# A change to a kernel

A Trainium2 kernel in raw Bass. Each change is traced through the code before it is run; then its result is given, and at the end why.

## The inputs

From the reference program:

~~~python
D_MODEL = 1024
BATCH = 1
SEQ = 512
DEPTH = 1
DEC_BATCH = 8
DEC_SEQ = 1
PAST_LEN = 1024
PAGE_SIZE = 128
MIX_WIDTH = D_MODEL
MLA_WIDTH = D_MODEL // 2
POOL_WIDTH = MIX_WIDTH - MLA_WIDTH
MLA_HEADS = 4
V_HEAD = MLA_WIDTH // MLA_HEADS
QK_NOPE = 128
QK_ROPE = 64
Q_LORA = 384
KV_LORA = 256
MLA_SCALE = (QK_NOPE + QK_ROPE) ** -0.5
Q_BLOCK = 128
POOL_WINDOWS = (2, 4, 8, 16)
POOL_GROUPS = len(POOL_WINDOWS)
POOL_GROUP_W = POOL_WIDTH // POOL_GROUPS
POOL_STATE = max(POOL_WINDOWS) - 1
N_MEM = 256
MEM_HEADS = 4
MEM_HEAD_DIM = D_MODEL // MEM_HEADS
MEM_SCALE = MEM_HEAD_DIM ** -0.5
D_FF = -(-8 * D_MODEL // (3 * 256)) * 256
IN_WIDTH = Q_LORA + KV_LORA + QK_ROPE + POOL_WIDTH
ROPE_THETA = 10000.0
EPS = 1e-6
kernel_name = "hymba_mla_pool_memxattn_step"
~~~

The reference program's inputs, by name, type and shape:

~~~text
x_prompt: float32 [1, 512, 1024]
x_sample: float32 [8, 1, 1024]
mem_prompt: float32 [1, 256, 1024]
cache_kv_latent: float32 [1, 80, 128, 256]
cache_k_rope: float32 [1, 80, 128, 64]
cache_pool: float32 [1, 8, 15, 512]
cache_mem_k: float32 [1, 8, 256, 4, 256]
cache_mem_v: float32 [1, 8, 256, 4, 256]
page_table: int32 [8, 8]
norm_mix: float32 [1, 1024]
w_in: float32 [1, 1024, 1216]
q_norm: float32 [1, 384]
w_uq: float32 [1, 384, 768]
kv_norm: float32 [1, 256]
w_uk: float32 [1, 256, 4, 128]
w_uv: float32 [1, 256, 4, 128]
w_pool: float32 [1, 4, 128, 128]
pool_scale: float32 [1, 512]
w_out: float32 [1, 1024, 1024]
norm_x: float32 [1, 1024]
mem_norm: float32 [1, 1024]
w_xq: float32 [1, 1024, 1024]
w_mk: float32 [1, 1024, 1024]
w_mv: float32 [1, 1024, 1024]
w_xo: float32 [1, 1024, 1024]
norm_ffn: float32 [1, 1024]
w_gate: float32 [1, 1024, 2816]
w_up: float32 [1, 1024, 2816]
w_down: float32 [1, 2816, 1024]
norm_final: float32 [1024]
~~~

## The kernel

This version passes the check below. Parts that the changes do not touch are left out, as marked.

~~~python
from contextlib import ExitStack
import numpy as np
import concourse.bass as bass
from concourse import mybir
F32 = mybir.dt.float32
F32R = mybir.dt.float32r
I32 = mybir.dt.int32
U32 = mybir.dt.uint32
ALU = mybir.AluOpType
ACT = mybir.ActivationFunctionType
AX = mybir.AxisListType.X
P = 128
# ... lines 13 to 15 left out
NB = 8
# ... lines 17 to 20 left out
NH = 4
# ... lines 22 to 41 left out
SQ = 32
# ... lines 43 to 86 left out
        self.at = {k: n for n, k in enumerate(keys)}
# ... lines 88 to 92 left out
def bank_order():
# ... lines 94 to 117 left out
    o += [("qls",), ("qd",)]
# ... lines 119 to 280 left out
def build(nc, a, consts, outs):
# ... lines 282 to 285 left out
    with ctx:
# ... lines 287 to 294 left out
        def at(name, shape, dt, offset):
            return nc.alloc_sbuf_tensor_at(name, [P] + shape, dt, offset=offset)
# ... lines 297 to 312 left out
        o_rstd = where["at"]
# ... lines 314 to 359 left out
        wukT = keep("wukT", [NH, KVL])
        o_cq = take(6 * RB)
        cqg_hi = at("cqg_hi", [3, T], F32R, o_cq)
        cqg_lo = at("cqg_lo", [3, T], F32R, o_cq + 3 * RB)
        PB = 10 * P * 4
        PT_hi = [at(f"PT_hi{i}", [10, P], F32R, o) for i, o in enumerate((o_wuk, o_rstd))]
        PT_lo = [at(f"PT_lo{i}", [10, P], F32R, o_wuk + PB * (i + 1)) for i in range(2)]
        o_ring = take(20480)
        x_nat = at("x_nat", [5, D], F32, o_ring)
        up = at("up", [4, NST + T], F32, o_ring)
        ws1 = at("ws1", [NST + T], F32, o_ring + 8576)
        ws2 = at("ws2", [NST + T], F32, o_ring + 10720)
        pm = [at(f"pm{i}", [T], F32, o_ring + 12864 + i * RB) for i in range(2)]
        v_hi = at("v_hi", [4, PW], F32R, o_ring)
        v_lo = at("v_lo", [4, PW], F32R, o_ring + 8192)
        prob = [at(f"prob{i}", [(i + 1) * P], F32, o) for i, o in
                enumerate((o_tmp + 1024, o_tmp + 1536, o_ring + 16384, o_ring + 17920))]
        o_ol = take(4 * RB)
        cq = at("cq", [3, T], F32, o_ol)
        qx = at("qx", [2, T], F32, o_ol)
        krx = at("krx", [T], F32, o_ol + 3 * RB)
        inv_diag = [at(f"inv_diag{i}", [P], F32, o_tmp + o) for i, o in enumerate((0, 512, 3584))] + [perm]
        kn_hi = at("kn_hi", [NH, TP], F32R, b0)
        kn_lo = at("kn_lo", [NH, TP], F32R, b0 + 8192)
        qr = at("qr", [NH, T], F32R, b0 + 16384)
        o_b3 = b0 + 16384 + 4 * RB
        pm_hi = [A_hi[:, 4 + g, :] for g in range(4)]
        pm_lo = [A_lo[:, 4 + g, :] for g in range(4)]
        wuk_raw = at("wuk_raw", [2, NH * NOPE], F32, a0)
        gains = at("gains", [P], F32, a0 + 4096)
        x_sq = at("x_sq", [4, D], F32, a0 + KD * RB)
        x_sq2 = at("x_sq2", [D], F32, a0 + 4 * RB)
        cp_nat = at("cp_nat", [PW], F32, a0 + 4096 + 512)
        c_nat = at("c_nat", [4, KVL], F32, a0 + KD * RB)
        kr_nat = at("kr_nat", [4, RP], F32, a0 + KD * RB + 4096)
        smp_nat = at("smp_nat", [KVL + RP], F32, a0 + KD * RB + 5120)
        us_nat = at("us_nat", [PW], F32, a0)
        ut_nat = at("ut_nat", [PW], F32, a0 + 2048)
# ... lines 398 to 403 stand in the diff
        cp_T = at("cp_T", [4, NB * NST], F32, o_pool)
        copies = at("copies", [P // SQ, P // SQ, SQ], F32, o_pool + TPP * RP * 4)
        CB, RPB = TPP * KVL * 4, TPP * RP * 4
        take(2 * RPB)
        c_at = [g0, g0 + CB, o_ol, o_b3, o_cq, o_ring, o_ring + CB, o_rstd]
        r_at = [g0 + 2 * CB, o_rstd + PB, o_pool + RPB, o_pool, o_cq + CB, o_cq + CB + RPB, o_ring + 2 * CB, o_wuk]
        past_c = [at(f"past_c{b}", [TPP, KVL], F32, c_at[b]) for b in range(NB)]
        past_r = [at(f"past_r{b}", [TPP, RP], F32, r_at[b]) for b in range(NB)]
        turned_c = at("turned_c", [2, TPP, KVL // SQ, SQ], F32, b0)
        turned_r = at("turned_r", [2, TPP, RP // SQ, SQ], F32, b0 + 2 * CB)
        o_s = b0 + 2 * (CB + RPB)
        S = at("S", [TPP, SQ], F32, o_s)
        own_nat = at("own_nat", [KVL], F32, o_s + 1024)
        PT = at("PT", [TPP, NB, NH], F32, o_s + 2048)
        S_part = [at(f"S_part{i}", [TPP * SQ], F32, o_keys + 1024 * i) for i in range(2)]
        o_rows = at("o_rows", [KVL], F32, o_keys + 2048)
        PS = TPP * SQ + NH
        P_pad = at("P_pad", [NB * PS], F32, b0)
        ols_hi = at("ols_hi", [2, NH, NB], F32R, o_s + 3072)
        ols_lo = at("ols_lo", [2, NH, NB], F32R, o_s + 3328)
        qrs = at("qrs", [NB, NH], F32, take(128))
        qs = at("qs", [NH, NB], F32, take(128))
        g_end = where["at"]
        where["at"] = g0
        q_hi = keep("q_hi", [KD, TP], F32R)
        q_lo = keep("q_lo", [KD, TP], F32R)
        m_nat = at("m_nat", [2, D], F32, g0)
        m_sq = at("m_sq", [2, D], F32, g0 + 8192)
        m_diag = at("m_diag", [2, P], F32, o_tmp)
        mT_hi = keep("mT_hi", [KD, NMEM], F32R)
        mT_lo = keep("mT_lo", [KD, NMEM], F32R)
        o_kv = take(3 * 8192)
        kv_at = [o_kv + 8192 * i for i in range(3)] + [a0 + 4 * RB * i for i in range(4)] + [b0 + 16384, g0, g0 + 16384]
        kv_slot = [at(f"kv_slot{i}", [2, D], F32, o) for i, o in enumerate(kv_at)]
        mv_hi = at("mv_hi", [2, 2, MD], F32R, o_kv)
        mv_lo = at("mv_lo", [2, 2, MD], F32R, o_kv + 4096)
        PTc_hi = at("PTc_hi", [2, TP], F32R, o_kv + 8192)
        PTc_lo = at("PTc_lo", [2, TP], F32R, o_kv + 12288)
# ... lines 442 to 446 left out
        q_nat = at("q_nat", [2, MD], F32, o_rstd)
        prod = at("prod", [MD], F32, o_rstd + 6144)
# ... lines 449 to 461 left out
        q_by = [at(f"q_by{i}", [2, MD], F32, o) for i, o in enumerate((o_rstd + 2048, o_rstd + 4096, o_tmp, take(2048)))]
# ... lines 463 to 521 left out
        q_zero = sem("q_zero")
        q_built = sem("q_built")
# ... lines 524 to 530 left out
        inv_placed = sem("inv_placed")
# ... lines 532 to 563 left out
        def pt_parts(i):
            cut = [(0, min(i + 1, 3), slice(i, i + 3 * min(i, 2) + 1, 3))]
            return cut + [(3, 4, slice(7, 8))] if i == 3 else cut
        def gain(row):
            return gT[:, row:row + 1]
        def full(eng, key):
            eng.wait_ge(bank_full[BANK[key] % RING], fill_count[key])
            return bank(key)
# ... lines 572 to 591 left out
        def freed(eng, key):
            if key[0] == "xt":
                copied(eng, key[1])
            elif key[0] in BY_LOW:
                eng.wait_ge(lo, SPLIT[key] + 1)
            elif key[0] in BY_REST:
                eng.wait_ge(rest_lo, REST[key] + 1)
            elif key[0] in BY_VALUE:
                eng.wait_ge(val, VAL[BY_VALUE[key[0]](*key[1:])] + 1)
            elif key[0] == "sc":
                eng.wait_ge(part_set, key[1] + 1)
            elif key[0] == "sx":
                eng.wait_ge(sig_set, 2 * key[1] + 1)
            else:
                eng.wait_ge(bank_free[BANK[key] % RING], free_count[key])
        def frees(ins, key):
            assert key in free_count
            ins.then_inc(bank_free[BANK[key] % RING], 1)
# ... lines 610 to 655 left out
        def used(eng, s):
# ... lines 657 to 662 left out
            elif s >= S_FFN:
                j, i = divmod(s - S_FFN, 2)
                full(eng, ("gu"[i], j, 1))
            elif s >= S_XO:
                full(eng, ("xo", s - S_XO, 1))
            elif s >= S_MEM:
# ... lines 669 to 673 left out
            elif s >= S_XQ:
                full(eng, ("xq", s - S_XQ, 1))
            elif s >= S_OUT:
                full(eng, ("o", OUT_ORDER[s - S_OUT], 1))
            elif S_OUT0 <= s < S_UVS:
                full(eng, ("o", s - S_OUT0, 0))
            elif s >= S_UK:
# ... lines 681 to 701 left out
        def pair_free(eng, q):
            if q >= NPAIR:
                eng.wait_ge(product, q - NPAIR + 1)
            elif PAIR_AT[q] < 6:
# ... lines 706 to 708 left out
        def home_free(eng, s):
# ... lines 710 to 712 left out
            elif s >= SPL:
# ... lines 714 to 742 left out
        def _(sp):
            def load_w(s):
                if S_DOWN <= s < S_DOWN + 2:
                    sp.wait_ge(piece_lo, PIECE["B22", NF - 2] + 1)
                elif S_DOWN + 2 <= s < S_DOWN + 4:
                    sp.wait_ge(piece_lo, PIECE["B22", NF - 1] + 1)
                elif s >= RAW:
# ... lines 750 to 757 left out
            for i in (0, 1):
                half = slice(i * 512, (i + 1) * 512)
# ... lines 760 to 772 left out
            for i in range(NPG):
                rows = slice(i * P // NPG, (i + 1) * P // NPG)
# ... lines 775 to 784 left out
            for s in range(S_OUT + 3, S_XQ + 2):
# ... lines 786 to 789 left out
                elif s < S_OUT + 8:
# ... lines 791 to 797 left out
            for i in range(2, len(MEM_TILES) + 2):
# ... lines 799 to 805 left out
                elif i in (9, 10, 11):
                    spent(sp, 8, 1)
                    load_kv(NB + i - 8)
                elif i in (12, 13):
                    full(sp, ("cs", 1, 1))
                    load_kv(NB + i - 8)
                elif i in (14, 15):
                    sp.wait_ge(v_used, i - 13)
                    load_kv(NB + i - 8)
            def load_b(j):
                if j == J0 + 1:
                    sp.wait_ge(w_lo, 2 * S_DOWN)
                elif j > J0 + 1:
# ... lines 819 to 841 left out
        def _(gp):
# ... lines 843 to 849 left out
            def squares(norm, src, chunks, at_, acc=acc, sq=sq):
                prev = {"nkv": None, "nq": "nkv", "nx": "nq", "nf": "nx"}[norm]
                chunks = list(chunks)
                for c in chunks:
                    for f in (0, 1):
# ... lines 855 to 861 left out
                        else:
                            step(gp.tensor_tensor(sq[:, :], x, x, ALU.mult))
                            ins = gp.tensor_tensor(acc[:, c0:c1], acc[:, c0:c1], sq[:, :], ALU.add)
# ... lines 865 to 877 left out
            gp.memset(q_diag[:, :], 0.0).then_inc(q_zero, 1)
            gp.wait_ge(q_zero, 1)
            gp.memset(place[:, :], 0.0).then_inc(q_zero, 1)
            gp.wait_ge(q_zero, 2)
            squares("nkv", "ckv", range(2), lambda c: cT[:, c, :])
            gp.wait_ge(ids_in, 16 * NPG)
            gp.wait_ge(rope_in, 16 * 3)
            gp.tensor_scalar(row_ids[:, :], page_ids[:, :], float(PAGE // TPP), row_in_page[:, 0:1],
                             ALU.mult, ALU.add).then_inc(rows_known, 1)
            gp.wait_ge(rows_known, 1)
            for n, g in enumerate((3, 2, 1, 0)):
                gp.wait_ge(val, VAL["up", g, 1] + 1)
                win, width = WINDOWS[g], NST + T
                src, made = up[:, g, :], pm[n % 2]
                for lvl in range(g + 1):
                    d = 1 << lvl
                    dst = (ws1, ws2)[(g - lvl) % 2]
                    step(gp.tensor_tensor(dst[:, 2 * d - 1:width], src[:, 2 * d - 1:width], src[:, d - 1:width - d], ALU.add))
                    src = dst
                x, ws = up[:, g, NST:width], ws1[:, NST:width]
                first, last = slice(0, win - 1), slice(TP, T)
                few, sample = sq[:, 0:win - 1], sq[:, 16:16 + NB]
                if n == 0:
                    gp.wait_ge(old_set, 4)
                if n >= 2:
                    gp.wait_ge(lo, SPLIT["pm", g + 2] + 1)
                step(gp.tensor_scalar(made[:, :], x[:, :], -float(win), 0.0, ALU.mult, ALU.add))
                step(gp.tensor_scalar(few, ws[:, first], float(win), 0.0, ALU.mult, ALU.add))
                step(gp.tensor_tensor(few, few, rcnt[:, g, first], ALU.mult))
                step(gp.tensor_tensor(sample, ps_[:, g, :], x[:, last], ALU.add))
                step(gp.tensor_tensor(made[:, first], made[:, first], few, ALU.add))
                step(gp.tensor_tensor(made[:, last], made[:, last], sample, ALU.add))
                gp.tensor_tensor(made[:, win - 1:TP], made[:, win - 1:TP], ws[:, win - 1:TP], ALU.add).then_inc(pm_made, 1)
                gp.wait_ge(pm_made, n + 1)
            squares("nq", "cq", range(KQ), lambda c: cq[:, c, :])
            c_rows = a["cache_kv_latent"][0].rearrange("n (p j) r -> (n p) (j r)", j=TPP)
            r_rows = a["cache_k_rope"][0].rearrange("n (p j) r -> (n p) (j r)", j=TPP)
            def gather(b):
                if b == 0:
# ... lines 917 to 922 stand in the diff
                    full(gp, ("in", 9, 1))
                elif b == 4:
                    gp.wait_ge(pv_done, NH)
                elif b >= 5:
                    gp.wait_ge(val, VAL["turned", b - 4] + 1)
                for dst, src in ((past_c[b], c_rows), (past_r[b], r_rows)):
                    n = src.shape[1]
                    gp.indirect_dma_start(dst.rearrange("p j r -> p (j r)") , None, src[:, :],
                                          bass.IndirectOffsetOnAxis(row_ids[:, :][:, b:b + 1], 0)).then_inc(c_in[b], 16)
            for n, (h, i) in enumerate(units()):
                gp.wait_ge(val, VAL["rs", h, i] + 1)
                if h:
                    full(gp, ("pt", h - 1, i))
                elif i < 2:
                    own_value = VAL["qr", 1, 1] + 1
                    gp.wait_ge(val, own_value)
                elif i == 2:
                    gp.wait_ge(rest_left, REST["v", 3] + 1)
                else:
                    full(gp, ("rotq", 1, 1))
# ... lines 943 to 948 stand in the diff
            gp.memset(P_pad[:, :], 0.0).then_inc(pad_set, 1)
            gp.wait_ge(past_mixed, 1)
            gp.wait_ge(val, VAL["memn",] + 1)
            for t in (0, 1):
                gp.tensor_scalar(m_diag[:, t, :], ident[:, :], mem_ss[:, 2 + t:3 + t], 0.0, ALU.mult, ALU.add).then_inc(mem_placed, 1)
            gp.wait_ge(val, VAL["xo1", OUT_ORDER[-1], 1] + 1)
            squares("nx", "xo1", range(KD), lambda c: xT[:, c, :], accx, sqx)
            for g, halves in enumerate(SPREADS):
                if g == 3:
                    full(gp, ("ssq", "nx"))
                    gp.memset(Pv_pad[:, :], 0.0).then_inc(vpad_set, 1)
                for i, members in enumerate(halves):
                    n = 2 * g + i
                    for h, _ in members:
                        gp.wait_ge(q_out[h], 16)
                    if n >= QBUF:
                        gp.wait_ge(q_spent, n - QBUF + 1)
                    (h0, b0_), (h1, b1_) = members[0], members[-1]
                    rows = q_rows[h0:h0 + 1, b0_:b1_ + 1, :] if h0 == h1 else q_rows[h0:h1 + 1, b0_:b0_ + 1, :]
                    gp.dma_start(q_by[n % QBUF][:, 0:len(members), :], rows.rearrange("h b d -> (h b) d").unsqueeze(0)
                                 .to_broadcast([P, len(members), MD])).then_inc(q_in[n % QBUF], 16)
            squares("nf", "xo2", range(KD), lambda c: xT[:, c, :])
        @block.scalar
        def _(act):
            splits = [0]
            def split_w(s):
                if s >= NSLOT:
                    return
                raw_loaded(act, s)
                home_free(act, s)
                for c0, c1 in pieces(s):
                    act.activation(whi[:, home(s), c0:c1], raw(s)[:, c0:c1], ACT.Copy).then_inc(w_hi, 1)
            def high(key, dst, src, scale=1.0):
                assert SPLIT[key] == splits[0], key
                splits[0] += 1
                act.activation(dst, src, ACT.Copy, scale=scale).then_inc(hi, 1)
            def after(key):
                act.wait_ge(val, VAL[key] + 1)
            def stage(key, dst, src):
                frees(act.activation(dst, src, ACT.Copy), key)
            def query_rows(h):
# ... lines 990 to 992 left out
                frees(act.activation(q_nat[0:NB, h % 2, :], full(act, ("qt", h))[0:NB, 0:MD], ACT.Copy, scale=rx[0:NB, 4:5]),
                      ("qt", h))
                freed(act, ("qt", h))
# ... lines 996 to 1013 left out
            for c in range(KD):
                if c % 2:
# ... lines 1016 to 1018 left out
                    act.activation(xT[:, c, 0:TP], b, ACT.Copy)
# ... lines 1020 to 1035 left out
            def turned_weights():
                for h in range(NH):
                    frees(act.activation(wukT[:, h, :], full(act, ("wuk", h))[:, 0:KVL], ACT.Copy), ("wuk", h))
                act.wait_ge(consts_in, 32)
                act.activation(copies[:, :, :, :], ident[:, :].rearrange("p (k x) -> p k x", x=SQ).unsqueeze(2)
                               .to_broadcast([P, P // SQ, P // SQ, SQ]), ACT.Copy).then_inc(copies_made, 1)
                act.activation(ident_r[:, :], ident[:, :], ACT.Copy).then_inc(mask_made, 1)
                act.activation(mask_r[:, :], mask[:, :], ACT.Copy, scale=1e-8).then_inc(mask_made, 1)
                act.activation(minus_r[:, :], ident[:, :], ACT.Copy, scale=-1.0).then_inc(mask_made, 1)
# ... lines 1045 to 1052 left out
            def rest_high(key, dst, src):
                assert REST[key] == rests[0]
                rests[0] += 1
                act.activation(dst, src, ACT.Copy).then_inc(rest_hi, 1)
            def rest_low(key, dst, src):
                act.wait_ge(rest_left, REST[key] + 1)
                act.activation(dst, src, ACT.Copy).then_inc(rest_lo, 1)
# ... lines 1060 to 1063 left out
            def query_high(h, f):
                c0, c1 = PROMPT[f]
                b = full(act, ("un", h, f))
                if f:
                    act.activation(qs[:, h, :], b[:, TH - NB:TH], ACT.Copy).then_inc(qs_raw, 1)
# ... lines 1069 to 1079 left out
            def rotary_raw(p):
                for f, (c0, c1) in enumerate(HALF):
                    stage(("ur", p, f), qx[:, p, c0:c1], full(act, ("ur", p, f))[:, 0:TH])
            def rotary_high(g):
                for f, (c0, c1) in enumerate(PROMPT):
                    after(("qr", g, f))
                    act.activation(qr[0:RP, 2 * g, c0:c1], qx[0:RP, g, c0:c1], ACT.Copy)
                    high(("qr", g, f), qr[RP:P, 2 * g + 1, c0:c1], qx[RP:P, g, c0:c1])
            for m in range(10):
# ... lines 1089 to 1105 left out
                if m == 8:
                    gained(0)
                    for t in range(4):
                        stage(("ct", t), c_nat[:, t, :], full(act, ("ct", t))[:, 0:KVL])
                    stage(("kt",), kr_nat[:, :, :], full(act, ("kt",))[:, 0:4 * RP].rearrange("p (t r) -> p t r", t=4))
                    stage(("smp",), smp_nat[0:NB, :], full(act, ("smp",))[0:NB, 0:KVL + RP])
                    pooled(0)
                    freed(act, ("ct", 3))
                    act.dma_start(o_kvp[0, 0].rearrange("(t p) r -> p t r", p=P), c_nat[:, :, :]).then_inc(stored, 16)
                    freed(act, ("kt",))
                    act.dma_start(o_krp[0, 0].rearrange("(t p) r -> p t r", p=P), kr_nat[:, :, :]).then_inc(stored, 16)
                    freed(act, ("smp",))
# ... lines 1118 to 1123 left out
            stage(("us",), us_nat[0:NB, :], full(act, ("us",))[0:NB, :])
            stage(("ut",), ut_nat[0:NST, :], full(act, ("ut",))[0:NST, :])
# ... lines 1126 to 1141 left out
            freed(act, ("us",))
            act.dma_start(o_pools[0, :, NST - 1, :], us_nat[0:NB, :]).then_inc(stored, 16)
            freed(act, ("ut",))
            act.dma_start(o_poolp[0, 0], ut_nat[0:NST, :]).then_inc(stored, 16)
            split_w(S_UV)
            act.wait_ge(stored, 16 * 7)
            query_high(0, 0)
            query_high(0, 1)
            query_low(0, 0)
            query_high(1, 0)
            query_low(0, 1)
            rotary_high(0)
            query_high(1, 1)
            query_low(1, 0)
            split_w(S_OUT0)
            query_high(2, 0)
            query_low(1, 1)
            query_high(2, 1)
            query_low(2, 0)
            rotary_high(1)
            query_high(3, 0)
            query_low(2, 1)
            query_high(3, 1)
            query_low(3, 0)
            split_w(S_OUT0 + 1)
            value_high(0)
            query_low(3, 1)
            for t in range(1, 4):
                value_high(t)
                value_low(t - 1)
            value_low(3)
            us = units()
            def exps(n):
                h, i = us[n]
                b = full(act, ("s", h, i))
                after(("negm", h, i))
                frees(act.activation(prob[i][:, :], b[:, 0:(i + 1) * P], ACT.Exp, bias=stat[:, 1, i:i + 1],
                                     scale=q_scale[:, i:i + 1], accum_out=stat[:, 2, i:i + 1]), ("s", h, i))
            def attended(h):
                act.wait_ge(pv_done, h + 1)
                high(("pv", h), A_hi[:, h, 0:TP], accO)
# ... lines 1183 to 1197 stand in the diff
                *most, (j0, j1, rows) = pt_parts(i)
                for k0, k1, r in most:
                    act.activation(PT_hi[h % 2][:, r, :], turned[:, k0:k1, :], ACT.Copy)
                high(("pt", h, i), PT_hi[h % 2][:, rows, :], turned[:, j0:j1, :])
                if n + 3 < len(us):
# ... lines 1203 to 1209 stand in the diff
            for b in range(NB):
                x = full(act, ("sc", b))
                if b >= 2:
                    act.wait_ge(folded, b - 1)
                act.activation(S_part[b % 2][:, :], x[:, 0:TPP * SQ], ACT.Copy).then_inc(part_set, 1)
                if b in (0, 2):
                    split_w(S_OUT0 + 3 + b // 2)
                if b == 5:
                    split_w(S_OUT0 + 5)
                if b == 6:
                    split_w(S_UVS)
            after(("bias",))
            act.activation(S[:, :, :].rearrange("p j t -> p (j t)"), accS, ACT.Exp, bias=srow[:, 5:6], scale=MLA_SCALE,
                           accum_out=srow[:, 6:7]).then_inc(s_exp, 1)
            act.activation(srow[0:SQ, 8:9], srow[0:SQ, 7:8], ACT.Exp, bias=srow[0:SQ, 5:6], scale=MLA_SCALE).then_inc(s_exp, 1)
            high(("ot",), ols_hi[:, :, :, :], full(act, ("ot",))[:, 0:2 * SQ].rearrange("p (r b h) -> p r h b", r=2, b=NB))
            split_w(S_OUT)
            high(("uvs",), A_hi[:, 0:NH, TP:T], full(act, ("uvs",))[:, 0:NH * NB].rearrange("p (h b) -> p h b", h=NH))
            split_w(S_OUT + 1)
            for n, m in enumerate(OUT_ORDER):
                split_w(S_OUT + n + 2)
                if n == MT_AT - 3:
                    act.wait_ge(mem_in, 32)
                    for t in (0, 1):
                        act.activation(m_sq[:, t, :], m_nat[:, t, :], ACT.Square, accum_out=mem_ss[:, t:t + 1]).then_inc(mem_sq, 1)
                for f, (c0, c1) in enumerate(HALF):
                    after(("xo1", m, f))
                    high(("xo1", m, f), B_hi[:, m, c0:c1], xT[:, m, c0:c1], gain(G_X + m))
                if n == MT_AT - 3:
                    roots("mem", mem_ss[:, 2:4])
                if n == MT_AT:
                    for k in range(4):
                        b = full(act, ("mt", k))
                        act.activation(mT_hi[:, 2 * k, :], b[:, 0:NMEM], ACT.Copy, scale=gain(G_MEM + 2 * k))
                        high(("mt", k), mT_hi[:, 2 * k + 1, :], b[:, NMEM:2 * NMEM], gain(G_MEM + 2 * k + 1))
            for m in range(KD):
                split_w(S_XQ + m + 2)
                if m == 0:
# ... lines 1248 to 1265 left out
            def key_tile(j):
                split_next(("mm", j))
                if j >= 4:
                    act.wait_ge(lo, SPLIT["mm", j - 4] + 1)
                    freed(act, ("mn", j // 2 - 2))
                stage(("mm", j), kv_T[:, j % 4, :], full(act, ("mm", j))[:, 0:NMEM])
                freed(act, ("mm", j))
# ... lines 1273 to 1276 left out
            def key_rows(h):
                dst = staged()
                stage(("mn", h), dst, full(act, ("mn", h)).rearrange("p (t c) -> p t c", t=2))
                freed(act, ("mn", h))
                store(o_mk, h)
            def value_tile(h):
# ... lines 1283 to 1287 left out
                act.activation(dst, b, ACT.Copy).then_inc(v_staged, 1)
                if h == 0:
                    spent(act, 7, 1)
                else:
                    freed(act, ("cpv", h - 2, 1)) if h >= 2 else None
# ... lines 1293 to 1295 left out
            def cexps(h):
# ... lines 1297 to 1299 left out
                for ip in (0, 1):
# ... lines 1301 to 1306 left out
                    frees(ins, ("cs", h, ip))
# ... lines 1308 to 1354 left out
            act.activation(co_nat[:, :], accO[:, 0:MD], ACT.Copy).then_inc(co_set, 1)
# ... lines 1356 to 1359 left out
            def piece_high(name, j):
# ... lines 1361 to 1366 left out
                act.activation(pair_hi[PAIR_AT[q % NPAIR]], piece_source(name, j), ACT.Copy).then_inc(piece_hi, 1)
# ... lines 1368 to 1414 left out
            def snapshot(dst, name, j):
                multiplied(act, name, j)
                act.activation(dst, bank(("sx", j))[:, 0:TH], ACT.Copy).then_inc(snap, 1)
# ... lines 1418 to 1480 left out
            for g, ts in enumerate(Y_GROUP):
# ... lines 1482 to 1488 left out
                act.activation(x_rows[:, t, :], x_rows[:, t, :], ACT.Copy, scale=y_rstd[:, t:t + 1]).then_inc(y_act, 1)
# ... lines 1490 to 1493 left out
        def _(dve):
# ... lines 1495 to 1524 left out
            def inverse_rms(norm, width, dst):
                for f, (c0, c1) in enumerate(HALF):
                    b = full(dve, ("ssq", norm, f))
                    value(("ms", norm, f), dve.tensor_scalar(dst[:, c0:c1], b[:, 0:TH], 1.0 / width, EPS, ALU.mult, ALU.add))
                dve.wait_ge(root, ROOTS.index(norm) + 1)
                step(dve.reciprocal(dst[:, :], dst[:, :]))
            def add_residual(key, out_key, m, f):
# ... lines 1532 to 1534 left out
                ins = dve.tensor_tensor(xT[:, m, c0:c1], b[:, 0:TH], xT[:, m, c0:c1], ALU.add)
# ... lines 1536 to 1545 left out
            dve.tensor_reduce(fold[:, :], ident[:, :].rearrange("p (g x) -> p x g", x=SQ), AX, ALU.add).then_inc(fold_set, 1)
# ... lines 1547 to 1573 left out
            dve.tensor_tensor_reduce(x_sq2[:, :], x_nat[:, 2, :], x_nat[:, 2, :], 1.0, 0.0, ALU.mult, ALU.add,
                                     n1[:, 2:3]).then_inc(x_squared, 1)
            dve.wait_ge(x_squared, 5)
            value(("ms", "n1"), dve.tensor_scalar(n1, n1, 1.0 / D, EPS, ALU.mult, ALU.add))
# ... lines 1578 to 1582 left out
            def rope(x, dst, rot_key, f, out_key):
# ... lines 1584 to 1587 left out
                frees(dve.tensor_tensor(tmp[:, 1, :], b[:, 0:TH], rope_s[:, c0:c1], ALU.mult), rot_key)
                freed(dve, rot_key)
                value(out_key, dve.tensor_tensor(dst[:, c0:c1], tmp[:, 0, :], tmp[:, 1, :], ALU.add))
            def evicted(m):
                key = IN_TILES[m]
                for f, (c0, c1) in enumerate(HALF):
                    if key[0] == "cq":
                        dst = cq[:, key[1], c0:c1]
                    elif key[0] == "ckv":
                        dst = cT[:, key[1], c0:c1]
                    elif key[0] == "krx":
# ... lines 1599 to 1611 left out
            for m in range(10):
# ... lines 1613 to 1620 left out
                if m == 3:
                    for g in range(4):
                        win = WINDOWS[g]
                        old = cp_T[:, g, :].rearrange("p (b t) -> p b t", b=NB)[:, :, NST - win + 1:NST]
                        dve.tensor_reduce(ps_[:, g, :], old, AX, ALU.add).then_inc(old_set, 1)
                if m == 4:
# ... lines 1627 to 1635 left out
                    dve.tensor_scalar(n1[0:NB, 4:5], b[0:NB, 4:5], 1.0 / KVL, EPS, ALU.mult, ALU.add).then_inc(n1_set, 1)
                    dve.wait_ge(n1_set, 2)
                    value(("ms", "nkv"), dve.tensor_scalar(n1[:, 0:4], b[:, 0:4], 1.0 / KVL, EPS, ALU.mult, ALU.add))
# ... lines 1639 to 1669 left out
            value(("ms", "nq"), dve.tensor_scalar(rq[:, :], full(dve, ("ssq", "nq"))[:, 0:4 + NB], 1.0 / QL, EPS, ALU.mult, ALU.add))
# ... lines 1671 to 1674 left out
            for g in (0, 1):
                for f in (0, 1):
                    freed(dve, ("ur", g, f))
# ... lines 1678 to 1699 left out
            step(dve.tensor_tensor(cols[:, 0], cols[:, 0], cols[:, 1], ALU.add))
            value(("sprod",), dve.tensor_tensor(cols[:, 0], cols[:, 0], cols[:, 2], ALU.add))
            for r in (0, 1):
                dve.tensor_copy(own_c[:, r], over_heads(cT[:, r, TP:T])).then_inc(own_set, 1)
            dve.wait_ge(q_zero, 2)
# ... lines 1705 to 1714 left out
                                                        ALU.mult, ALU.mult))
            def normalise(n):
                h, i = us[n]
                freed(dve, ("s", h, i))
                value(("rs", h, i), dve.reciprocal(stat[:, 3, i:i + 1], stat[:, 2, i:i + 1]))
            def attended(h):
                dve.wait_ge(pv_done, h + 1)
                low(("pv", h), A_lo[:, h, 0:TP], accO, A_hi[:, h, 0:TP])
            def turn_pages(j0, j1):
                dve.transpose(turned_c[:, 0, j0:j1].rearrange("p j k t -> p (j k t)"),
                              past_c[0][:, j0:j1].rearrange("p j r -> p (j r)"))
            def turn_first(part):
                if part == 0:
                    dve.wait_ge(c_in[0], 32)
                    turn_pages(0, 3)
                elif part == 1:
                    turn_pages(3, 6)
                else:
                    full(dve, ("s", NH - 1, 3))
                    turn_pages(6, 8)
                    value(("turned", 0), dve.transpose(turned_r[:, 0].rearrange("p j k t -> p (j k t)"),
                                                       past_r[0].rearrange("p j r -> p (j r)")))
            maxes(0)
            maxes(1)
            maxes(2)
            normalise(0)
            for n, (h, i) in enumerate(us):
                if n + 1 < len(us):
                    normalise(n + 1)
                if n + 3 < len(us):
                    maxes(n + 3)
                b = full(dve, ("pt", h, i))
                turned = b[:, 0:(i + 1) * P].rearrange("p (j q) -> p j q", j=i + 1)
                *most, (j0, j1, rows) = pt_parts(i)
                dve.wait_ge(hi, SPLIT["pt", h, i] + 1)
                for k0, k1, r in most:
                    rest(PT_lo[h % 2][:, r, :], turned[:, k0:k1, :], PT_hi[h % 2][:, r, :])
# ... lines 1752 to 1758 stand in the diff
                if n == 0:
                    frees(dve.tensor_copy(srow[0:SQ, 7:8], full(dve, ("snew",))[0:SQ, 0:1]), ("snew",))
            attended(NH - 1)
            groups = [slice(SQ * i, SQ * (i + 1)) for i in range(P // SQ)]
            def gather_rows(column):
                for i, g in enumerate(groups):
                    ins = dve.tensor_copy(srow[0:SQ, i:i + 1], srow[g, column:column + 1])
                step(ins)
            def turn(b):
                dve.wait_ge(c_in[b], 32)
                if b >= 2:
                    full(dve, ("sc", b - 2))
                dve.transpose(turned_c[:, b % 2].rearrange("p j k t -> p (j k t)"), past_c[b].rearrange("p j r -> p (j r)"))
                value(("turned", b), dve.transpose(turned_r[:, b % 2].rearrange("p j k t -> p (j k t)"),
                                                   past_r[b].rearrange("p j r -> p (j r)")))
            for b in range(1, NB):
                if b in ADDED:
                    add_residual(("o", ADDED[b], 0), ("xo1", ADDED[b], 0), ADDED[b], 0)
                turn(b)
                if b in (1, 3):
                    split_w(S_OUT0 + 3 + b // 2)
            freed(dve, ("snew",))
            dve.wait_ge(folded, NB)
            step(dve.tensor_reduce(srow[:, 4:5], accS, AX, ALU.max))
            gather_rows(4)
            step(dve.reduce_max(srow[0:SQ, 9:10], srow[0:SQ, 0:4], AX))
            step(dve.tensor_tensor(srow[0:SQ, 9:10], srow[0:SQ, 9:10], srow[0:SQ, 7:8], ALU.max))
            step(dve.tensor_scalar(srow[0:SQ, 10:11], srow[0:SQ, 9:10], -MLA_SCALE, None, ALU.mult))
            for g in groups:
                ins = dve.tensor_copy(srow[g, 5:6], srow[0:SQ, 10:11])
            value(("bias",), ins)
            dve.wait_ge(s_exp, 2)
            value(("own_p",), dve.tensor_scalar(diag[0:SQ, :], ident[0:SQ, 0:SQ], srow[0:SQ, 8:9], None, ALU.mult))
            step(dve.transpose(PT[:, :, :, :].rearrange("p j b h -> p (j b h)"), S[:, :, :].rearrange("p j t -> p (j t)")))
            dve.wait_ge(pad_set, 1)
            pad = P_pad[:, :].rearrange("p (b x) -> p b x", x=PS)[:, :, 0:TPP * SQ].rearrange("p b (j c) -> p b j c", c=SQ)
            value(("spread_p",), dve.tensor_copy(pad[:, :, :, 0:NH], PT[:, :, :, :].rearrange("p j b h -> p b j h")))
            gather_rows(6)
            step(dve.tensor_reduce(srow[0:SQ, 9:10], srow[0:SQ, 0:4], AX, ALU.add))
            step(dve.tensor_tensor(srow[0:SQ, 9:10], srow[0:SQ, 9:10], srow[0:SQ, 8:9], ALU.add))
# ... lines 1799 to 1819 left out
            for n, m in enumerate(OUT_ORDER):
# ... lines 1821 to 1829 left out
                if n == MT_AT - 3:
                    dve.wait_ge(mem_sq, 2)
                    value(("ms", "mem"), dve.tensor_scalar(mem_ss[:, 2:4], mem_ss[:, 0:2], 1.0 / D, EPS, ALU.mult, ALU.add))
# ... lines 1833 to 1842 left out
            def scores_of(g):
                for i, members in enumerate(SPREADS[g]):
                    slot_ = (2 * g + i) % QBUF
                    dve.wait_ge(q_in[slot_], 16 * ((2 * g + i) // QBUF + 1))
                    for n, (h, b) in enumerate(members):
                        keys = cached(dve, b)
                        for m2 in (0, 1):
                            ins = dve.tensor_tensor_reduce(
                                prod[:, :], keys[:, m2, h * MD:(h + 1) * MD], q_by[slot_][:, n, :],
                                1.0, 0.0, ALU.mult, ALU.add, Sc[:, b, m2, h:h + 1])
# ... lines 1853 to 1858 left out
            dve.tensor_reduce(s_acc[:, :], s_sq[:, :, :].rearrange("p c b -> p b c"), AX, ALU.add).then_inc(s_summed, 1)
            for m in range(KD):
                split_w(S_XQ + m + 2)
                if m == 0:
                    b = full(dve, ("ssq", "nxs"))
                    step(dve.memset(rx[:, 4:5], 1.0))
                    value(("ms", "nxs"), dve.tensor_scalar(rx[0:NB, 4:5], b[0:NB, 0:1], 1.0 / D, EPS, ALU.mult, ALU.add))
# ... lines 1866 to 1873 left out
                if m == 6:
                    b = full(dve, ("ssq", "nx"))
                    value(("ms", "nx"), dve.tensor_scalar(rx[:, 0:4], b[:, 0:4], 1.0 / D, EPS, ALU.mult, ALU.add))
# ... lines 1877 to 1900 left out
            def normalised(h):
                for ip in (0, 1):
                    freed(dve, ("cs", h, ip))
# ... lines 1904 to 1922 left out
            frees(dve.reduce_max(top, b[0:NB * NH, 0:P], AX), ("cmxt",))
            freed(dve, ("cmxt",))
# ... lines 1925 to 1930 left out
            frees(dve.tensor_copy(cols[:, 3].rearrange("p b h -> p (b h)"), b[:, 0:NB * NH]), ("cmxb",))
            freed(dve, ("cmxb",))
            value(("cdif",), dve.tensor_tensor(Dc[:, :, :, :], Sc[:, :, :, :], inner(cols[:, 3], 2), ALU.subtract))
            dve.wait_ge(c_exp, 1)
            value(("csum",), dve.tensor_reduce(cols[:, 6], Pcs[:, :, :, :].rearrange("p b j h -> p b h j"), AX, ALU.add))
# ... lines 1936 to 1941 left out
            frees(ins, ("ctot",))
            freed(dve, ("ctot",))
# ... lines 1944 to 1975 left out
            def mixed_corner(j):
                own(("T13", j))
                lows_made("T2", j - 1)
                value(("T2", j), dve.tensor_tensor(t2[:, :], t13[:, WB:2 * WB], raw_block("B11", j), ALU.add))
# ... lines 1980 to 2006 left out
            def token_sum(i):
                a11, a12, a21, a22 = (xg[:, k0:k0 + 4, c0:c1] for c0, c1 in HALF for k0 in (0, 4))
                x, y, op = {1: (a21, a22, ALU.add), 2: (S_sum[:, 0], a11, ALU.subtract),
# ... lines 2010 to 2016 left out
            def scaled_up(j, f):
                c0, c1 = HALF[f]
                b = full(dve, ("u", j, f))
                frees(dve.tensor_tensor(upv[j % 2][:, c0:c1], b[:, 0:TH], rstd[:, c0:c1], ALU.mult), ("u", j, f))
# ... lines 2021 to 2025 left out
            for j in range(J0):
# ... lines 2027 to 2063 left out
                for f in (0, 1):
                    freed(dve, ("u", j, f))
# ... lines 2066 to 2068 left out
            def second_up(j):
                dve.wait_ge(snap, 3 * (j - J0) + 3)
                u = upv[j % 2][:, TH:T]
                value(("u1", j), dve.tensor_tensor(u, bank(("sy", j))[:, 0:TH], u, ALU.add))
            def first_up(j):
                multiplied(dve, "B22", j)
                u = upv[j % 2][:, 0:TH]
                value(("u0", j), dve.tensor_tensor(u, bank(("sy", j))[:, 0:TH], u, ALU.add))
            def first_gate(j):
                multiplied(dve, "B21", j)
                g = gate[j % 2][:, 0:TH]
                value(("g0", j), dve.tensor_tensor(g, bank(("sz", j))[:, 0:TH], g, ALU.add))
# ... lines 2081 to 2148 left out
            for g, ts in enumerate(Y_GROUP):
# ... lines 2150 to 2152 left out
                step(dve.tensor_reduce(r, y_ss[:, ts[0]:ts[-1] + 1, :], AX, ALU.add))
                value(("ms", "nz", g), dve.tensor_scalar(r, r, 1.0 / D, EPS, ALU.mult, ALU.add))
# ... lines 2155 to 2168 left out
        def _(pe):
            uses, order = [0], bank_order()
            def out(key):
# ... lines 2172 to 2174 left out
                if n >= RING:
                    freed(pe, order[n - RING])
# ... lines 2177 to 2356 left out
            def rotated(g):
                for f, (c0, c1) in enumerate(HALF):
                    freed(pe, ("ur", g, f))
# ... lines 2360 to 2389 left out
            for h in range(NH):
                freed(pe, ("wuk", h))
# ... lines 2392 to 2398 left out
            b = out(("qd",))
# ... lines 2400 to 2411 left out
            filled(ins, ("qd",))
            def scores(h, i):
                if i == 0:
                    pe.wait_ge(rest_lo, REST["un", h, 1] + 1)
                q, n = slice(i * P, (i + 1) * P), (i + 1) * P
# ... lines 2417 to 2446 left out
                for k in chunks:
                    ins = mm3(b_first[:, 0:TH], w(S_OUT0, k), (A_hi[:, k, 0:TH], A_lo[:, k, 0:TH]), k == 4, k == NH - 1)
                return ins
            for n, (h, i) in enumerate(us):
                b = out(("pt", h, i))
                pe.wait_ge(inv_placed, n + 1)
                for j in range(i + 1):
                    ins = pe.matmul(b[:, j * P:(j + 1) * P], prob[i][:, j * P:(j + 1) * P], inv_diag[i][:, :], start=True, stop=True)
                filled(ins, ("pt", h, i))
                if n + 4 < len(us):
                    scores(*us[n + 4])
                if i == 0 and h:
                    values(h - 1)
                if n == len(us) - 3:
                    weights(S_OUT0)
                    b_first = out(("o", 0, 0))
                    first_out(range(4, KD))
                elif n > len(us) - 3:
                    split(("pv", n - len(us) + 3))
                    first_out(((0, 1), (2,))[n - len(us) + 2])
            values(NH - 1)
            b = out(("own",))
            pe.wait_ge(own_set, 2)
            for r in (0, 1):
                ins = pe.transpose(b[0:SQ, r * P:(r + 1) * P], own_c[:, r].rearrange("p b h -> p (b h)"), ident[:, :])
            filled(ins, ("own",))
            def past_scores(b):
                bank = out(("sc", b))
                after(("turned", b))
                for k in range(NK):
                    strip = slice(k % 4 * SQ, (k % 4 + 1) * SQ)
                    x = turned_c[:, b % 2, :, k, :] if k < KVL // SQ else turned_r[:, b % 2, :, k - KVL // SQ, :]
                    c = (k * NB + b) * G16
                    ins = pe.matmul(bank[strip, 0:TPP * SQ].rearrange("p (j t) -> p j t", j=TPP), q_diag[:, c:c + SQ], x,
                                    start=(k < 4), stop=(k + 4 >= NK), skip_group_check=True)
                filled(ins, ("sc", b))
            def fold_scores(b):
                pe.wait_ge(part_set, b + 1)
# ... lines 2485 to 2492 stand in the diff
            A = lambda c0, c1: [(A_hi[:, k, c0:c1], A_lo[:, k, c0:c1]) for k in range(KD)]
            def out_first(m):
# ... lines 2495 to 2501 stand in the diff
                    fold_scores(b - 1)
            fold_scores(NB - 1)
            out_first(4)
            after(("own_p",))
            freed(pe, ("own",))
            pe.matmul(accO[0:SQ, 0:KVL], diag[0:SQ, :], own_nat[0:SQ, :], start=True, stop=False, skip_group_check=True)
            after(("spread_p",))
            for b in range(NB):
                for j in range(TPP):
                    c = b * TPP * SQ + j * SQ
                    strip = slice(j % 4 * SQ, (j % 4 + 1) * SQ)
                    ins = pe.matmul(accO[strip, 0:KVL], P_pad[:, c:c + SQ], past_c[b][:, j, :],
                                    start=(b == 0 and 0 < j < 4), stop=(b == NB - 1 and j >= 4), skip_group_check=True)
            ins.then_inc(past_mixed, 1)
            weights(S_OUT0 + 5)
            b5 = out(("o", 5, 0))
            def last_first(k0, k1):
                for k in range(k0, k1):
                    ins = mm3(b5[:, 0:TH], w(S_OUT0 + 5, k), (A_hi[:, k, 0:TH], A_lo[:, k, 0:TH]), k == 0, k == KD - 1)
                return ins
            last_first(0, 4)
            b = out(("ot",))
            after(("rows",))
            for r in (0, 1):
                ins = pe.matmul(b[:, r * SQ:(r + 1) * SQ], o_rows[:, r * P:(r + 1) * P], fold[:, :], start=True, stop=True)
            filled(ins, ("ot",))
            filled(last_first(4, KD), ("o", 5, 0))
            split(("ot",))
            weights(S_UVS)
            b = out(("uvs",))
            for h in range(NH):
                for r in (0, 1):
                    ins = mm3(b[:, h * NB:(h + 1) * NB], w(S_UVS, r, h * P), (ols_hi[:, r, h, :], ols_lo[:, r, h, :]), r == 0, r == 1)
            filled(ins, ("uvs",))
            B = lambda c0, c1: [(B_hi[:, k, c0:c1], B_lo[:, k, c0:c1]) for k in range(KD)]
            for n, m in enumerate(OUT_ORDER):
                weights(S_OUT + n)
# ... lines 2539 to 2581 left out
            def key_rows(h):
                b = out(("mn", h))
                for i in (0, 1):
                    freed(pe, ("mm", 2 * h + i))
# ... lines 2586 to 2589 left out
            def value_tile(h):
                b = out(("mv", h))
                for i in (0, 1):
                    s = S_MEM + MEM_TILES.index(("mv", h, i))
                    weights(s)
                    for t in (0, 1):
                        rows = slice(t * P, (t + 1) * P)
# ... lines 2597 to 2606 left out
            def mem_scores(h):
                split(("mm", 2 * h + 1))
                for ip in (0, 1):
                    b = out(("cs", h, ip))
                    for i in (0, 1):
                        q = slice((2 * ip + i) * P, (2 * ip + i + 1) * P)
# ... lines 2613 to 2624 left out
            def mixed(h):
                split(("cpt", h, 1))
                split(("mv", h))
                for dc in (0, 1):
                    b = out(("cpv", h, dc))
                    for mb in (0, 1):
                        c = slice(dc * P, (dc + 1) * P)
# ... lines 2632 to 2726 left out
            def mul(b, name, j, left, first):
# ... lines 2728 to 2731 left out
                for k in range(4):
                    c = slice(k * P, (k + 1) * P)
# ... lines 2734 to 2801 left out
            for f, (c0, c1) in enumerate(HALF):
                b = out(("d", KD - 1, f))
                for part, (k0, k1) in enumerate(DPART):
# ... lines 2805 to 2811 left out
                    elif f == 0 and part == 1:
# ... lines 2813 to 2815 left out
                    elif f == 1 and part == 0:
# ... lines 2817 to 2863 left out
~~~

## The check

Each version is built for the chip and then run in the instruction-level simulator with its race detector on. The run must end, and the outputs must be finite and agree with the reference within bounds. A version can fail by a data race, a semaphore race, a deadlock, NaN or inf, wrong values, a read of memory that it has not written, or a refusal by the build. The simulator fills memory that was never written with NaN and refuses most reads of bytes that still belong to an earlier tile.

## Change 1, to the kernel above

~~~diff
--- before.py
+++ after.py
@@ -398,6 +398,7 @@
         NK = (KVL + RP) // SQ
         G16 = (P // SQ) * NH
         q_diag = keep("q_diag", [NK * NB * G16 + G16])
+        qd_rows = at("qd_rows", [NK * NB * NH], F32, o_rstd + PB)
         q_diag_by = q_diag[:, 0:NK * NB * G16].rearrange("p (x i h) -> p x i h", i=P // SQ, h=NH)
         place = keep("place", [P + SQ])
         o_pool = where["at"]
@@ -917,6 +918,8 @@
                     full(gp, ("qd",))
                     gp.wait_ge(own_set, 2)
                     gp.wait_ge(val, VAL["sprod",] + 1)
+                elif b == 1:
+                    gp.wait_ge(q_built, P // SQ)
                 elif b == 2:
                     gp.wait_ge(lo, SPLIT["qr", 1, 1] + 1)
                 elif b == 3:
@@ -943,6 +946,14 @@
                 gp.tensor_scalar(inv_diag[i][:, :], ident[:, :], stat[:, 3, i:i + 1], 0.0, ALU.mult, ALU.add).then_inc(inv_placed, 1)
                 if n in (2, 4, 6, 8):
                     gather(n // 2 - 1)
+                if n == 0:
+                    freed(gp, ("qd",))
+                if n < P // SQ:
+                    group = slice(SQ * n, SQ * (n + 1))
+                    gp.wait_ge(inv_placed, n + 1)
+                    gp.tensor_scalar(q_diag_by[group, :, n, :], qd_rows[group, :].rearrange("p (x h) -> p x h", h=NH), 1.0, 0.0,
+                                     ALU.mult, ALU.add).then_inc(q_built, 1)
+                    gp.wait_ge(q_built, n + 1)
             for b in range(4, NB):
                 gather(b)
             full(gp, ("sc", NB - 1))
@@ -1183,15 +1194,7 @@
             exps(0)
             exps(1)
             exps(2)
-            x = full(act, ("qd",))
-            act.wait_ge(q_zero, 1)
-            for i in range(P // SQ):
-                group = slice(SQ * i, SQ * (i + 1))
-                ins = act.activation(q_diag_by[group, :, i, :], x[group, 0:NK * NB * NH].rearrange("p (x h) -> p x h", h=NH), ACT.Copy)
-                if i < P // SQ - 1:
-                    ins.then_inc(q_built, 1)
-                else:
-                    frees(ins, ("qd",))
+            stage(("qd",), qd_rows[:, :], full(act, ("qd",))[:, 0:NK * NB * NH])
             for n, (h, i) in enumerate(us):
                 b = full(act, ("pt", h, i))
                 turned = b[:, 0:(i + 1) * P].rearrange("p (j q) -> p j q", j=i + 1)
@@ -1203,7 +1206,7 @@
                     exps(n + 3)
                 if i == 1 and h:
                     attended(h - 1)
-                if n == 1:
+                if n == 4:
                     split_w(S_OUT0 + 2)
             attended(NH - 1)
             stage(("own",), own_nat[0:SQ, :], full(act, ("own",))[0:SQ, 0:KVL])
@@ -1752,7 +1755,7 @@
                 low(("pt", h, i), PT_lo[h % 2][:, rows, :], turned[:, j0:j1, :], PT_hi[h % 2][:, rows, :])
                 if i == 1 and h:
                     attended(h - 1)
-                if n == 1:
+                if n == 4:
                     split_w(S_OUT0 + 2)
                 if n >= len(us) - 3:
                     turn_first(n - len(us) + 3)
@@ -2485,8 +2488,8 @@
                 c = SQ - NH - NH * b
                 pe.matmul(accS, place[:, c:c + P], S_part[b % 2][:, :], start=(b == 0), stop=(b == NB - 1),
                           skip_group_check=True).then_inc(folded, 1)
-            pe.wait_ge(q_built, P // SQ - 1)
-            freed(pe, ("qd",))
+            pe.wait_ge(q_built, P // SQ)
+            past_scores(0)
             split(("pv", NH - 1))
             pe.wait_ge(fold_set, 2)
             filled(first_out((3,)), ("o", 0, 0))
@@ -2495,7 +2498,8 @@
                 weights(S_OUT0 + m)
                 tile(("o", m, 0), S_OUT0 + m, A(0, TH))
             for b in range(NB):
-                past_scores(b)
+                if b:
+                    past_scores(b)
                 if b < 3:
                     out_first(b + 1)
                 if b:
~~~

### Trace

1. The hunks in order.
- New SBUF tensor `qd_rows`, [128, NK·NB·NH] fp32, at `o_rstd + PB`.
- `gather(1)` gains `gp.wait_ge(q_built, P // SQ)`, value 4.
- GpSimd unit loop: `freed(gp, ("qd",))` at n = 0; for n < 4 a `tensor_scalar` from `qd_rows[group]` into `q_diag_by[group, :, n, :]`, with `inv_placed` and `q_built` waits.
- ScalarE: the four copies from bank `("qd",)` into `q_diag_by` give way to one `stage` into `qd_rows`; `act.wait_ge(q_zero, 1)` and three `q_built` increments go.
- ScalarE and VectorE: `split_w(S_OUT0 + 2)` moves from n = 1 to n = 4.
- TensorE: waits `q_built >= 4` instead of 3, drops `freed(pe, ("qd",))`, issues `past_scores(0)` earlier.
- TensorE: the `b` loop skips `past_scores(0)`.

2. Shapes and bytes. NK = (256 + 64) / 32 = 10, so `qd_rows` holds 10·8·4 = 320 fp32, 1280 bytes, and fits the 512 columns of the bank. `q_diag_by[group, :, n, :]` is [32, 80, 4] since 10·8·16 / (4·4) = 80, and the rearranged source is [32, 80, 4]. PB = 10·128·4 = 5120. `PT_hi[1]` at `o_rstd` ends at byte 5120, exactly where `qd_rows` starts. TPP is defined in left-out lines; the row-id scale `PAGE // TPP` and `turn_pages(6, 8)` give TPP = 8, so RPB = 8·64·4 = 2048. `past_r[1]` sits at `r_at[1] = o_rstd + PB`, bytes 5120 to 7168, and `past_c[7]` at `o_rstd`, bytes 0 to 8192. Both cover `qd_rows` (5120 to 6400). No space is taken.

3. Legality of the new GpSimd instruction. Both operands are SBUF, fp32, immediates as scalars, starting at partitions 0, 32, 64, 96. The Trainium skill, page "GPSIMD Engine Reference", says GpSimd has no PSUM access; the only PSUM read left is ScalarE's `stage`. Input and output use the same partitions, so each core stays within its own 16.

4. Who writes `qd_rows` before it is read? `stage(("qd",), qd_rows[:, :], ...)` writes all 128 partitions and 320 columns, and `frees` attaches the `bank_free` increment to that activation. GpSimd's `freed(gp, ("qd",))` at n = 0 falls to the `else` branch, the same call TensorE made before, and precedes the four reads. One increment for the key is made, as before, so `free_count` agrees. That the PE fills 320 columns on all partitions is in lines 2400 to 2411; the removed copies read those same four groups and columns. The read is covered.

5. Can that wait be met by another increment on the ring slot? The next increment on `bank_free[BANK % RING]` belongs to the next bank in that slot, which `out` releases only after `freed(pe, order[n - RING])` on `("qd",)`. The count rises one step at a time, each ordered behind the last.

6. Does the ScalarE write into `o_rstd + 5120..6400` hit an earlier tenant? The declarations around `o_rstd` (lines 314 to 359) are left out. Of the printed ones, `q_nat`, `q_by` and `prod` belong to the later cross-attention phase. The `stage` follows `exps(2)`, after all projections that ScalarE has waited on, and `full(act, ("qd",))`. The printed lines show no live tenant there.

7. The DMA into `past_r[1]`. Gathers run at n = 2, 4, 6, 8 for b = 0, 1, 2, 3. Trips: n = 0 `q_built` 1, n = 1 gives 2, n = 2 `gather(0)` then 3, n = 3 gives 4, each followed by `gp.wait_ge(q_built, n + 1)`. At n = 4 `gather(1)` waits for 4, so all four reads of `qd_rows` have completed before the DMA issues, and the `stage` write before them through step 4. `gather(0)` at n = 2 writes `g0` and `g0 + 2 * CB`, a region whose timing is unchanged; `q_diag` was already being written in this window, by ScalarE. `past_c[7]` is gathered after the loop, on the same queue behind those waits. Closed.

8. Waits removed with the ScalarE block. `act.wait_ge(q_zero, 1)` ordered the zeroing of `q_diag` before the copies. The writer is now GpSimd, which itself ran `gp.wait_ge(q_zero, 1)` right after the memset. The same page warns that consecutive Pool instructions are no barrier between cores; here a semaphore wait stands between them. `q_built` now has one incrementer, serialised by its own waits, and reaches 4 exactly. TensorE's `q_built >= 4` covers all four groups, which is what the dropped `freed` covered for the fourth.

9. Neighbours on GpSimd. Before each new instruction stands `gp.wait_ge(inv_placed, n + 1)`, met by the increment just issued, total n + 1. After it stands the `q_built` wait. The `inv_placed` count seen by TensorE is unchanged.

10. A cycle? At n = 0 GpSimd issues the `inv_placed` increment first, then waits for `stage`. ScalarE reaches `stage` after `exps(0..2)`, which need score banks and `negm` values for n = 0 to 2, issued before the TensorE unit loop and needing nothing from the GpSimd unit loop; `filled(ins, ("qd",))` precedes `scores`. The old block stood at the same place. TensorE's `q_built` wait comes after its whole unit loop. No cycle.

11. `past_scores(0)` moved ahead. Does it break the bank order? `out(("sc", 0))` followed `out(("own",))` before, as `first_out((3,))` uses `b_first` without `out`; it still does. Fill counts are per ring slot. `("o", 0, 0)` is taken at n = 13, then `("pt")` for n = 14, 15, possibly a bank in `values`, `("own",)`, `("sc", 0)`. If RING made `("sc", 0)` reuse the slot of `("o", 0, 0)`, it would wait for `add_residual`, placed in the VectorE loop; RING and `bank_order` are left out. Its other wait, `("turned", 0)`, comes from `turn_first(2)` at VectorE n = 15, which needs `full(("s", 3, 3))` and `("pt", 3, 3)`, both issued earlier. `split(("pv", 3))` now comes later and depends on `values(3)`, also earlier. The groups in `b_first` and the `sc` bank are in different banks, so `start` flags do not interfere.

12. `split_w(S_OUT0 + 2)` at n = 4. On ScalarE it stays between `S_OUT0 + 1` and `S_OUT0 + 3`, and no other `split_w` lies in the unit loop, so `w_hi` and `w_lo` counts keep their order on both engines. Its consumer is `out_first(2)`, after the loop. `home_free` is then waited later, which only loosens it. Whether a raw load waits on this split is in left-out lines; anything waiting on it is delayed by three units, and `weights(S_OUT0)` at n = 13 needs an earlier split.

13. Weighing. No printed line shows a fault. The riskiest new access is the gather DMA into `past_r[1]` over `qd_rows`, closed by `gp.wait_ge(q_built, P // SQ)` in `gather(1)`; the read of `qd_rows` is closed by `freed(gp, ("qd",))`. Open only in unprinted lines are the earlier tenant at `o_rstd + PB` and the ring distance of step 11. The version is expected to pass.

Verdict before the run: it passes the check (chance of passing: 82 in 100).

### Result

The version failed with a data race.

~~~text
RaceCondition: Serialization hazard (Pool instruction with Q7 core 4 reading SBUF partitions 64-79 then Pool instruction with Q7 core 0 reading SBUF partitions 64-79): the earlier instruction completes at semaphore $149 >= 32 and engine Pool has only waited for $149 >= 0 when the current instruction issues; two Q7 cores both reading, or both writing, the same 16 SBUF partitions at the same time can corrupt data and hang the Pool engine (seen on trn2 hardware). Make the Pool engine wait for the earlier instruction's completion before it issues the current one.
Earlier instruction:
I-736 :  PL DMACopy out=[dt.float32@past_r0_146_set:[[512, 128], [1, 512]]] in=[dt.float32@in_cache_k_rope_dram_set:[[512, 1280], [1, 512]], dt.uint32@row_ids_80_set:[[8, 128], [1, 1]], R[Pool_last_index_734]] queue=qPoolDynamic mode=Copy oob_is_err=True cce_op=AluOpType.bypass single_packet=False ant_dge_precooked=False  update:S[c_in0]+=16
Current instruction:
I-738 :  PL TensorScalarPtr wait:S[inv_placed]>=3 out=[dt.float32@q_diag_133_set+82952:[[1296, 32], [16, 80], [1, 4]]] in=[dt.float32@qd_rows_134_set+20480:[[320, 32], [1, 320]], 1, 0] op0=AluOpType.mult reverse0=False op1=AluOpType.add reverse1=False apply_transpose=False is_tensor_scalar_addr=False is_scalar_tensor_tensor=False is_tensor_tensor_scan=False negate_second_output=False  update:S[q_built]++1
~~~

## Trying a fix

I-736 is the rope DMA of `gather(0)`: its Pool instruction reads `row_ids` on 128 partitions, so Q7 core 4 reads 64-79. It completes at 32 on `c_in[0]`; Pool has waited for 0. I-738 is the change's `tensor_scalar` for n = 2. Its operand starts at partition 64, so core 0 reads 64-79. Step 3 gave each core its own 16 partitions regardless of the start; its wait, `inv_placed` >= 3, covers only `inv_diag`. The change's `if n < P // SQ` placed this copy just after the gather issued at n = 2. The n = 3 copy, starting at 96, has the same slip. Either Pool waits for `c_in[0]` >= 32 or the copies precede `gather(0)`. The latter adds no DMA wait: group 0 stays at n = 0, groups 1 to 3 go to n = 1, each followed by its `q_built` wait.

~~~diff
--- before.py
+++ after.py
@@ -949,10 +949,11 @@
                 if n == 0:
                     freed(gp, ("qd",))
-                if n < P // SQ:
-                    group = slice(SQ * n, SQ * (n + 1))
+                if n < 2:
                     gp.wait_ge(inv_placed, n + 1)
-                    gp.tensor_scalar(q_diag_by[group, :, n, :], qd_rows[group, :].rearrange("p (x h) -> p x h", h=NH), 1.0, 0.0,
-                                     ALU.mult, ALU.add).then_inc(q_built, 1)
-                    gp.wait_ge(q_built, n + 1)
+                    for k in ((0,), range(1, P // SQ))[n]:
+                        group = slice(SQ * k, SQ * (k + 1))
+                        gp.tensor_scalar(q_diag_by[group, :, k, :], qd_rows[group, :].rearrange("p (x h) -> p x h", h=NH), 1.0, 0.0,
+                                         ALU.mult, ALU.add).then_inc(q_built, 1)
+                        gp.wait_ge(q_built, k + 1)
             for b in range(4, NB):
                 gather(b)
~~~

All four reads of `qd_rows` now complete before `gather(0)` issues, and each shifted-core copy is bracketed by waits. `q_built` still reaches exactly 4, so `gather(1)` and TensorE are served. No memory or semaphore is added, and `stage` has already filled every group. The remaining risks were hidden by the early stop: the moved `split_w(S_OUT0 + 2)`, the earlier `past_scores(0)` with its ring slot, and left-out lines. Those look sound in the printed order. Chance of passing: 84 in 100.

The patched version passed the check.

The run confirms that finishing all four copies before `gather(0)` removes the race. The patched version was not run on a chip. The patch cures the fault with no wait on `c_in[0]`, and gives up the spread of one copy per trip: trip n = 1 now carries three. The wait on `q_built` in `gather(1)` is redundant but harmless. The moved `split_w(S_OUT0 + 2)` and the earlier `past_scores(0)` passed with the whole, not alone.

## Why change 1 failed

The rule comes from the message: two Q7 cores must not both read, or both write, the same 16 partitions at the same time. The cores are counted from the start partition of a compute instruction's operand, so an operand that starts above partition 0 shifts them.

In the passing kernel the compute instruction after a gather in the unit loop is the `inv_diag` one over all 128 partitions, likely on the same cores. The message reports corruption and hangs on trn2.

The trace in hindsight. Step 9 went wrong: "Before each new instruction stands `gp.wait_ge(inv_placed, n + 1)`, met by the increment just issued". On trip n = 2, `gather(n // 2 - 1)` is printed between that increment and the new instruction, so its true neighbours are two indirect DMAs. Step 7 listed "n = 2 `gather(0)` then 3" but compared only the DMA destinations, never the index read of `row_ids[:, :][:, b:b + 1]`. Step 3's "each core stays within its own 16" would hold for operands that start at partition 0, not for the groups at 32, 64 and 96. The unordered pair was visible in the printed loop. Step 13 was therefore wrong to say that no printed line shows a fault, and to name the gather into `past_r[1]` the riskiest new access. The byte counts of step 2 hold. Steps 6 and 11 named open points, not faults; the patched version keeps those lines.

To carry over. When a GpSimd compute instruction starts above partition 0, list trip by trip the Pool instructions before and after it, near or not, gathers included. Where different cores of the two both read, or both write, the same 16 partitions, Pool must wait for the earlier one's completion before it issues the later one. The checker rejected such a pair even though the two read different tensors, because different Q7 cores read the same 16 partitions.
